# A change to a kernel

A Trainium2 kernel in raw Bass. Each change is traced through the code before it is run; then its result is given, and at the end why.

## The inputs

From the reference program:

~~~python
D_MODEL = 1024
BATCH = 1
SEQ = 256
DEPTH = 2
DEC_BATCH = 8
DEC_SEQ = 1
PAST_LEN = 2048
PAGE_SIZE = 128
MIX_DIM = 2 * D_MODEL
RWKV_DIM = MIX_DIM // 2
RWKV_HEAD = 64
RWKV_HEADS = RWKV_DIM // RWKV_HEAD
DECAY_LORA = 64
AAA_LORA = 64
GATE_LORA = 160
RWKV_PROJ = 3 * RWKV_DIM + DECAY_LORA + AAA_LORA + GATE_LORA
RWKV_GN_EPS = 64e-5
SC_DIM = MIX_DIM // 4
SC_WIDTH = 3
SC_PROJ = 3 * SC_DIM
SSM_DIM = MIX_DIM // 4
SSM_HEADDIM = 64
SSM_HEADS = SSM_DIM // SSM_HEADDIM
SSM_GROUPS = 2
SSM_STATE = 128
SSM_CONV = 4
SSM_CONV_DIM = SSM_DIM + 2 * SSM_GROUPS * SSM_STATE
SSM_PROJ = SSM_DIM + SSM_CONV_DIM + SSM_HEADS
SSD_CHUNK = 128
IN_COLS = RWKV_PROJ + SC_PROJ + SSM_PROJ
D_FF = 2816
NORM_EPS = 1e-6
kernel_name = 'hymba_rwkv7_shortconv_mamba2_macaron_step'
~~~

The reference program's inputs, by name, type and shape:

~~~text
x_prompt: float32 [1, 256, 1024]
x_sample: float32 [8, 1, 1024]
state_rwkv_shift: float32 [2, 8, 3360]
state_rwkv_wkv: float32 [2, 8, 16, 64, 64]
state_sc_buf: float32 [2, 8, 2, 512]
state_ssm_conv: float32 [2, 8, 3, 1024]
state_ssm: float32 [2, 8, 8, 64, 128]
norm_ffn1: float32 [2, 1024]
ffn1_w_in: float32 [2, 1024, 5632]
ffn1_w_out: float32 [2, 2816, 1024]
norm_mix: float32 [2, 1024]
w_in: float32 [2, 1024, 6440]
rwkv_mu: float32 [2, 3360]
rwkv_w0: float32 [2, 1024]
rwkv_w2: float32 [2, 64, 1024]
rwkv_a0: float32 [2, 1024]
rwkv_a2: float32 [2, 64, 1024]
rwkv_g2: float32 [2, 160, 1024]
rwkv_k_k: float32 [2, 1024]
rwkv_k_a: float32 [2, 1024]
rwkv_r_k: float32 [2, 16, 64]
rwkv_ln_w: float32 [2, 1024]
rwkv_ln_b: float32 [2, 1024]
sc_conv_w: float32 [2, 3, 512]
sc_norm: float32 [2, 512]
ssm_conv_w: float32 [2, 4, 1024]
ssm_conv_b: float32 [2, 1024]
ssm_dt_bias: float32 [2, 8]
ssm_A_log: float32 [2, 8]
ssm_D: float32 [2, 8]
ssm_norm: float32 [2, 512]
w_out: float32 [2, 2048, 1024]
norm_ffn2: float32 [2, 1024]
ffn2_w_in: float32 [2, 1024, 5632]
ffn2_w_out: float32 [2, 2816, 1024]
norm_final: float32 [1024]
~~~

## The kernel

This version passes the check below. Parts that the changes do not touch are left out, as marked.

~~~python
from contextlib import ExitStack
import numpy as np
import concourse.bass as bass
from concourse import mybir
F32 = mybir.dt.float32
F32R = mybir.dt.float32r
ALU = mybir.AluOpType
ACT = mybir.ActivationFunctionType
AX = mybir.AxisListType
P = 128
D = 1024
T = 256
NS = 8
N = T + NS
# ... lines 15 to 18 left out
HS = 64
RT = 8
RWKV_PROJ = 3 * D + 64 + 64 + 160
XT = 27
SC = 512
ST = SC // P
# ... lines 25 to 29 left out
NCH = T // C
# ... lines 31 to 35 left out
ROWS_A = (("norm_mix", 8), ("norm_ffn2", 8), ("rwkv_mu", 27), ("rwkv_w0", 8), ("rwkv_a0", 8),
          ("rwkv_k_k", 8), ("rwkv_k_a", 8), ("rwkv_r_k", 8), ("rwkv_ln_w", 8), ("rwkv_ln_b", 8))
# ... lines 38 to 45 left out
def shape_constants():
    i = np.arange(P)
    same = (i[:, None] // C) == (i[None, :] // C)
    parts = {}
# ... lines 50 to 55 stand in the diff
    def level_t(b):
        return (k // (2 * b) == j // (2 * b)) & (k % (2 * b) >= b) & (j % (2 * b) < b)
    parts["first"] = level_t(1) * 1.0
    parts["levels"] = np.concatenate([level_t(b) for b in LEVELS], 1) * 1.0
    t = np.arange(T)
    parts["neg"] = np.concatenate([np.where(t[None, :] >= i[:, None], 0.0, -1e30),
                                   np.where(i[None, :] >= i[:, None], 0.0, -1e30)], 1)
    parts["scan"] = np.tile((np.arange(C + 1) > 0) * 1.0, NCH)[None, :].repeat(P, 0)
    at, where = 0, {}
    for name, a in parts.items():
# ... lines 66 to 73 left out
class Part:
# ... lines 75 to 80 left out
    def finish(self):
        while self.slot is not None:
            self.slot = next(self.program, None)
# ... lines 84 to 92 left out
    def s(self, name):
        if name not in self.named:
            self.named[name] = self.sem(name)
        return self.named[name]
# ... lines 97 to 109 left out
class Stream:
# ... lines 111 to 147 left out
    def split_hi(self, act, n):
        if n >= len(self.halves):
            return
        p, _, w, k = self.halves[n]
        if p >= len(self.resident):
            act.wait_ge(self.loaded[(p - len(self.resident)) % self.raw_ring], self.landed[p])
        if n >= self.RING:
            act.wait_ge(self.used, n - self.RING + 1)
        act.activation(self.hi[n % self.RING][:, 0:k, 0:w], self._raw(n), ACT.Copy).then_inc(self.hi_ready, 1)
# ... lines 157 to 191 left out
class Env:
    def const(self, name):
        at, n = CONST_WHERE[name]
        return self.cst[:, at:at + n]
    def col(self, name, i=0, n=1):
        return self.cols[:, COL[name] + i:COL[name] + i + n]
class Norm(Follower):
    def __init__(self, st, env, tag, gain, bank, h_hi, h_lo, rs, sq, rt, x_ready=None):
        self.env, self.gain, self.bank, self.x_ready = env, gain, bank, x_ready
# ... lines 201 to 213 left out
    def act_square(self, act):
        if self.x_ready is not None:
            act.wait_ge(self.x_ready, KT)
        act.activation(self.sq[:], self.env.x[:], ACT.Square).then_inc(self.squared, 1)
    def dve_fold(self, dve):
        dve.wait_ge(self.squared, 1)
        for i, w in enumerate((4, 2, 1)):
            if i:
                dve.wait_ge(self.folded, i)
            dve.tensor_tensor(self.sq[:, 0:w], self.sq[:, 0:w], self.sq[:, w:2 * w], ALU.add).then_inc(self.folded, 1)
    def pe_mean(self, pe):
        pe.wait_ge(self.folded, 3)
        pe.matmul(self.env.ps[:, self.bank, 0:N], self.env.const("mean"), self.sq[:, 0], start=True, stop=True).then_inc(self.summed, 1)
# ... lines 227 to 238 left out
    def __init__(self, st, env, layer, x_ready=None):
        self.env, self.layer, self.x_ready = env, layer, x_ready
# ... lines 241 to 282 left out
class Ffn:
    def __init__(self, st, env, tag, ws, base, norm, place, bank_free, following=None, side=None, mean_after=1, h_made=False):
        self.env, self.ws, self.base, self.norm, self.bank_free = env, ws, base, norm, bank_free
# ... lines 286 to 300 left out
        ws, base, buf = self.ws, self.base, self.buf
# ... lines 302 to 329 left out
    def dve(self, dve):
        ws, base, buf, env, rs = self.ws, self.base, self.buf, self.env, self.norm.rs
# ... lines 332 to 361 left out
        for mt in range(KT):
# ... lines 363 to 372 left out
            dve.scalar_tensor_tensor(out=env.x[:, mt], in0=pr[:, mt % 2], scalar=0.5, in1=env.x[:, mt],
                                     op0=ALU.mult, op1=ALU.add).then_inc(self.x_added, 1)
# ... lines 375 to 389 left out
        ws, base, env, norm = self.ws, self.base, self.env, self.norm
# ... lines 391 to 419 left out
        self.env = env
# ... lines 421 to 456 left out
        env, ps = self.env, self.env.ps
# ... lines 458 to 472 left out
        env, ps = self.env, self.env.ps
# ... lines 474 to 548 left out
        self.env, self.d, self.x_ready = env, d, x_ready
# ... lines 550 to 554 left out
        env = self.env
# ... lines 556 to 561 left out
        env = self.env
# ... lines 563 to 569 left out
        env, ident = self.env, self.env.const("ident")
# ... lines 571 to 575 left out
        env, ident = self.env, self.env.const("ident")
# ... lines 577 to 596 left out
        env = self.env
# ... lines 598 to 605 left out
        env = self.env
# ... lines 607 to 614 left out
        env, y = self.env, self.d["y_prompt"][0].rearrange("(a p) f -> a p f", p=P)
# ... lines 616 to 643 left out
def front_stage(nc, env, mix, layer, d):
    with Stage(nc, f"front{layer}") as st:
        s, ps, at = st.s, env.ps, mix.place
        ident, mean, head = env.const("ident"), env.const("mean"), env.const("head")
# ... lines 648 to 665 left out
        ws = Stream(st, KT, pieces, halves, raw_ring=3, resident=env.first_raw, made=(env.first_hi, env.first_lo), on_dve={*range(0, base, 2), *range(1, len(halves), 2),
                                                                    *range(base + 4, base + 14, 2), *range(base + 26, base + 43, 2),
                                                                    *range(base + 48, base + H, 2)})
        order = [m for kind, m in tiles if kind in ("rwkv", "tail")]
# ... lines 670 to 708 left out
        with nc.Block() as block:
# ... lines 710 to 928 left out
            def _(dve):
# ... lines 930 to 976 left out
                def side(dve):
# ... lines 978 to 1010 left out
                    for c in range(2):
                        dve.tensor_tensor(xdt[:, c], ps[:, B + c, :].rearrange("p (h e) -> p h e", h=8),
                                          tok[:, 2 + c].unsqueeze(2).to_broadcast([P, 8, HS]), ALU.mult).then_inc(s("xdt_done"), 1)
                    for j in range(4):
                        yield 14 + 2 * j
                        for h in (2 * j, 2 * j + 1):
# ... lines 1017 to 1020 left out
                            dve.scalar_tensor_tensor(out=seg[:, h % 2, 0:T], in0=ps[:, A, c0:c0 + T], scalar=tok[:, 0, h:h + 1],
                                                     in1=neg[:, 0:T], op0=ALU.subtract, op1=ALU.add).then_inc(s("seg_done"), 1)
                            dve.scalar_tensor_tensor(out=seg[:, h % 2, T:384], in0=ps[:, A, c0 + P:c0 + T], scalar=tok[:, 1, h:h + 1],
                                                     in1=neg[:, T:384], op0=ALU.subtract, op1=ALU.add).then_inc(s("seg_done"), 1)
# ... lines 1025 to 1039 left out
                    for m in range(4):
                        dve.scalar_tensor_tensor(out=ym[:, m, 0:T], in0=xa[:, m, 0:T], scalar=env.dcol[:, m:m + 1],
                                                 in1=ps[:, B + m // 2, (m % 2) * T:(m % 2) * T + T], op0=ALU.mult,
                                                 op1=ALU.add).then_inc(s("y_done"), 1)
# ... lines 1044 to 1049 left out
                    for i in range(4):
# ... lines 1051 to 1055 left out
                        dve.wait_ge(s("u_done"), ST)
                        done = conv_prompt(dve, s("uconv"), acc[:, i, 0:T], u[:, i], lambda j: env.col("sc_conv_w", 4 * j + i), 3, done)
                    for m in range(4):
                        yield 28 + 2 * m + m // 2
                        if m == 3:
                            dve.wait_ge(s("sc_ms"), 1)
                            dve.tensor_scalar(sc_root[:], ps[:, EB, 0:N], D / SC, NORM_EPS, ALU.mult, ALU.add).then_inc(s("sc_read"), 1)
# ... lines 1063 to 1096 left out
                    for g in range(2):
                        dve.wait_ge(s("ssm_ms"), g + 1)
                        dve.tensor_scalar(root[:, g], ps[:, B + g, 0:N], D / 256, NORM_EPS, ALU.mult, ALU.add).then_inc(s("ssm_read"), 1)
                    def cumulate(p):
# ... lines 1101 to 1104 left out
                        dve.tensor_tensor_scan(mix.cum[:, p].rearrange("p c t -> p (c t)"), env.const("scan"),
                                               mix.cum[:, p].rearrange("p c t -> p (c t)"), 0.0, ALU.mult,
                                               ALU.add).then_inc(s("cum_sum"), 1)
# ... lines 1108 to 1178 left out
            def _(pe):
# ... lines 1180 to 1185 left out
                def side(pe):
# ... lines 1187 to 1286 left out
                    for slot in range(39, 51):
# ... lines 1288 to 1301 left out
                        if slot < 43:
                            for p in (2 * slot - 78, 2 * slot - 77):
# ... lines 1304 to 1308 left out
                                pe.matmul(ps[:, B + p % 2, 0:N], head, nrm[:, p], start=True, stop=True).then_inc(s("norm_ps"), 1)
                        for p in {44: (0, 1), 46: (2, 3), 49: (4, 5), 50: (6, 7)}.get(slot, ()):
# ... lines 1311 to 1315 left out
                            pe.matmul(ps[:, B + p % 2, 0:N], head, rk[:, p % 2], start=True, stop=True).then_inc(s("bonus_ps"), 1)
# ... lines 1317 to 1334 left out
    mix = Mix()
    with ExitStack() as ctx:
        aligned = lambda a: (a + 31) // 32 * 32
        xs_at, ys_at, mix.xs, mix.ys = env.xs_at, env.ys_at, env.xs, env.ys
        def rounded(name, address, first):
            return nc.alloc_sbuf_tensor_at(f"{name}_{layer}", [P, RT, N], F32R, offset=address + 4 * N * first)
        mix.short_hi, mix.short_lo = rounded("short_hi", xs_at, 8), rounded("short_lo", ys_at, 0)
        mix.y_hi, mix.y_lo = rounded("y_hi", xs_at, 16), rounded("y_lo", xs_at, 0)
# ... lines 1343 to 1360 left out
def back_stage(nc, env, mix, layer, d):
    LV, V = len(LEVELS), 5
    KK, DEC, MB, KEY, REC = range(V)
    with Stage(nc, f"back{layer}") as st:
        s, ps, at = st.s, env.ps, mix.place
# ... lines 1366 to 1368 left out
        pq = st.sb("decays", [P, 2, 2, NCH, C + 1])
# ... lines 1370 to 1391 left out
        rows = st.sb("sample_rows", [P, V, NS, HS])
        prod, outer = st.sb("prod", [P, NS, HS]), st.sb("outer", [P, 2, NS, HS])
        sav = st.sb("sample_sa", [P, NS])
        state, fin = st.sb("sample_wkv", [P, 2, NS, HS]), st.sb("final_state", [C, 2, P])
        r, k, v = mix.xs[:, 0:8], mix.xs[:, 8:16], mix.xs[:, 16:24]
        ident, cau, eye2 = env.const("ident"), env.const("cau2"), env.const("eye2")
        first, levels = env.const("first"), env.const("levels")
# ... lines 1399 to 1401 left out
        fout = d["p_wkv"][layer, 0].rearrange("(m h) i j -> m i h j", h=2)
        STEPS = 8
# ... lines 1404 to 1416 stand in the diff
            return sum(1 for (pair, j), n in copied.items() if j and n <= copied[p, i])
        def load_row(e, m, n):
            for h in range(2):
                e.dma_start(rows[half[h], n].rearrange("p b j -> p (b j)"),
# ... lines 1421 to 1427 stand in the diff
            for c in range(KT // 2):
                halves += [(len(pieces), off * P, P, KT) for off in range(2)]
# ... lines 1430 to 1433 left out
        ws = Stream(st, KT, pieces, halves, raw_ring=3, on_dve={*range(1, len(halves), 2), *range(OUT_HALVES + 4, len(halves), 2)}, buffers=(
            [at(f"out_raw{i}", o, [P, KT, 2 * P]) for i, o in enumerate((12288, 37760, 29184))],
            [at(f"out_hi{i}", o, [P, KT, P], F32R) for i, o in enumerate((0, 4096, 8192, 20736))],
            [at(f"out_lo{i}", o, [P, KT, P], F32R) for i, o in enumerate((24832, 63104, 67200, 71296))]))
# ... lines 1438 to 1448 left out
        with nc.Block() as block:
            @block.sync
            def _(sp):
# ... lines 1452 to 1454 left out
                for n in range(V):
                    sp.dma_start(row_mem[n].rearrange("f b j -> b f j"),
                                 flat[n * NS:(n + 1) * NS, 0:D].rearrange("b (f j) -> b f j", j=HS)).then_inc(s("scratch"), 16)
# ... lines 1458 to 1462 left out
                for m in range(RT):
# ... lines 1464 to 1467 left out
                    for n, used in ((KK, 1), (DEC, 3), (MB, 4), (KEY, 0), (REC, 7)):
                        if n == KEY:
                            sp.wait_ge(s("key_row_used"), m + 1)
                        else:
                            sp.wait_ge(s("step"), STEPS * m + used)
                        if m + 1 < RT:
                            load_row(sp, m + 1, n)
                        if n == KEY:
                            sp.wait_ge(s("step"), STEPS * m + 6)
# ... lines 1477 to 1489 left out
            def _(pool):
# ... lines 1491 to 1504 left out
                def level(p, i):
                    n = order_of[p, i]
                    if n >= 2:
                        pool.wait_ge(s("t1_ps"), n - 1)
                    pool.tensor_tensor(lev[:, n % 2], gm[:, p % 3, :, 0],
                                       levels[:, i * C:(i + 1) * C].unsqueeze(1).to_broadcast([P, 4, C]),
                                       ALU.mult).then_inc(s("lev_done"), 1)
                def key_row(m):
                    pool.wait_ge(s(f"row{KEY}_in"), 32 * (m + 1))
                    if m:
                        pool.wait_ge(s("step"), STEPS * (m - 1) + 6)
                    pool.tensor_tensor(outer[:, 1], rows[:, KEY], v[:, m, T:N].unsqueeze(2).to_broadcast([P, NS, HS]),
                                       ALU.mult).then_inc(s("key_row_used"), 1)
                def short_split_lo(q):
                    pool.wait_ge(s("short_hi"), q + 1)
                    c = slice(2 * q, 2 * q + 2)
                    pool.tensor_tensor(short_lo[:, c], mix.ys[:, c], short_hi[:, c].bitcast(F32), ALU.subtract).then_inc(s("short_lo"), 1)
                for g in range(RT + 1):
                    b = g - 1
                    if g < RT:
                        pool.wait_ge(s("masked"), 2 * g + 2)
                        if g >= 3:
# ... lines 1527 to 1539 stand in the diff
                    if b >= 0:
# ... lines 1541 to 1552 stand in the diff
                    ws.split_lo(pool, n)
                ffn.pool(pool)
            @block.scalar
            def _(act):
                def decays(p):
                    if p >= 3:
                        act.wait_ge(s("weighed"), 4 * (p - 2))
                    for i, sign in enumerate((-DECAY, DECAY)):
                        act.activation(pq[:, p % 2, i], mix.cum[:, p], ACT.Exp, scale=sign).then_inc(s("pq_done"), 1)
                def tokens(p, part):
                    act.wait_ge(s("tok_ps"), 2 * p + part + 1)
                    if part == 0:
                        act.activation(tok[:, p % 3, 0:2].rearrange("p a c f -> p (a c f)"), ps[:, GB, :], ACT.Copy).then_inc(s("tok_in"), 1)
                    else:
                        act.activation(tok[:, p % 3, 2].rearrange("p c f -> p (c f)"), ps[:, GB + 1, 0:T], ACT.Copy).then_inc(s("tok_in"), 1)
                        act.activation(rw[:, p % 2, :, 1].rearrange("p (h c) f -> p h c f", h=2),
                                       ps[:, GB + 1, T:2 * T].rearrange("p (c h f) -> p h c f", c=2, h=2), ACT.Copy).then_inc(s("tok_in"), 1)
                def t1_copy(p, i):
                    n = order_of[p, i]
                    act.wait_ge(s("t1_ps"), n + 1)
                    if n >= 2:
                        act.wait_ge(s("u_ps"), n - 1)
                    act.activation(t1[:, n % 2].rearrange("p q t -> p (q t)"), ps[:, T1B, 0:4 * C], ACT.Copy).then_inc(s("t1_in"), 1)
                def x_copy(p, i):
                    if i:
                        act.wait_ge(s("u_ps"), order_of[p, i - 1] + 1)
                    else:
                        act.wait_ge(s("x_ps"), p + 1)
                    act.activation(x[:, p % 2].rearrange("p q t -> p (q t)"), ps[:, XB + p % 2, 0:4 * C], ACT.Copy).then_inc(s("x_in"), 1)
                def rv_copy(p):
                    act.wait_ge(s("rv_ps"), p + 1)
                    act.activation(rw[:, p % 2, :, 0], ps[:, WB, 0:4 * C].rearrange("p (q f) -> p q f", q=4), ACT.Copy).then_inc(s("rv_in"), 1)
                def uw_copy(p):
                    act.wait_ge(s("uw_ps"), p + 1)
                    act.activation(uw[:].rearrange("p q a f -> p (q a f)"), ps[:, WB, :], ACT.Copy).then_inc(s("uw_in"), 1)
                def state_copy(p, c):
                    n = 4 * p + c
                    act.wait_ge(s("st_ps"), n + 1)
                    act.activation(state_at[:, c], ps[:, EB + c % 2, G0 + c // 2 * C:G0 + c // 2 * C + C], ACT.Copy,
                                   scale=cend[:, p, c:c + 1]).then_inc(s("st_in"), 1)
# ... lines 1593 to 1603 left out
                def short_split_hi(q):
                    c = slice(2 * q, 2 * q + 2)
                    if q == 0:
                        act.wait_ge(s("weighed"), 4 * (RT - 1))
# ... lines 1608 to 1617 stand in the diff
                def inverse_roots(first_pair, end, batch):
                    c = slice(first_pair, end)
# ... lines 1620 to 1624 left out
                def shift_rows(i):
                    w = min(4, XT - 4 * i) * P
                    act.wait_ge(s("shift_ps"), i + 1)
                    if i >= 4:
                        act.wait_ge(s(f"shift_stored{i % 4}"), 32)
                    act.activation(sh_rows[:, i % 4, 0:w], ps[0:9, SHIFT_BANK[i], 0:w], ACT.Copy).then_inc(s("shift_rows_done"), 1)
                def shift_store(i):
                    c = slice(512 * i, min(512 * i + 512, RWKV_PROJ))
                    w = c.stop - c.start
                    act.wait_ge(s("shift_rows_done"), i + 1)
                    act.dma_start(d["p_shift"][layer][0:1, c], sh_rows[0:1, i % 4, 0:w]).then_inc(s(f"shift_stored{i % 4}"), 16)
                    act.dma_start(d["s_shift"][layer][:, c], sh_rows[1:9, i % 4, 0:w]).then_inc(s(f"shift_stored{i % 4}"), 16)
# ... lines 1637 to 1641 left out
                act.wait_ge(s("cend"), 1)
                for g in range(RT + 2):
# ... lines 1644 to 1721 stand in the diff
                    if g == 1:
                        shift_rows(6)
                        shift_store(5)
                        shift_store(6)
                    if c >= 0:
                        state_copy(c, 3)
                        y_copy(c)
                    if g == RT - 1:
                        for i in range(4):
                            act.wait_ge(s(f"shift_stored{i}"), 32 if i == 3 else 64)
                        ws.split_hi(act, 0)
                        ws.split_hi(act, 1)
# ... lines 1734 to 1741 left out
                act.activation(v[:, EARLY:RT - 1], v[:, EARLY:RT - 1], ACT.Ln, bias=env.eps[:, 1:2], scale=1.0 / HS).then_inc(s("var_ln"), 1)
                final_copy(RT - 1)
                act.wait_ge(s("var_ps"), RT)
                act.activation(v[:, RT - 1], ps[:, WB, 0:N], ACT.Ln, bias=env.eps[:, 1:2], scale=1.0 / HS).then_inc(s("var_ln"), 1)
# ... lines 1746 to 1760 left out
            def _(dve):
                def mask(p, h):
                    dve.wait_ge(s("g_ps"), p + 1)
                    dve.tensor_tensor(gm[:, p % 3, 2 * h:2 * h + 2].rearrange("p c (a k) t -> p (c a) (k t)", a=2),
                                      ps[:, GB + h, :].rearrange("p (a t) -> p a t", a=4),
                                      cau[:].unsqueeze(1).to_broadcast([P, 4, 2 * C]), ALU.mult).then_inc(s("masked"), 1)
                def start(p):
                    dve.wait_ge(s("first_done"), p + 1)
                    dve.tensor_tensor(xt[:, p % 3], xt[:, p % 3], eye2.unsqueeze(1).to_broadcast([P, 4, C]),
                                      ALU.add).then_inc(s("start"), 1)
                def turn_blocks(p, i):
                    flat = lambda a: a.rearrange("p q t -> p (q t)")
                    dve.wait_ge(s("x_in"), copied[p, i])
                    dve.transpose(flat(xt[:, p % 3]), flat(x[:, p % 2])).then_inc(s("xt_in"), 1)
                def finish(p):
                    dve.wait_ge(s("u_ps"), order_of[p, 4] + 1)
                    dve.tensor_tensor(xt[:, p % 3], xt[:, p % 3], ps[:, XB + p % 2, 4 * C:8 * C].rearrange("p (q t) -> p q t", q=4),
                                      ALU.add).then_inc(s("xt_up"), 1)
                def transfer(p):
                    by_chunk = lambda a: a.rearrange("p (c o) t -> p o c t", o=2)
                    banks = lambda c0: ps[:, EB:EB + 2, c0:c0 + P].rearrange("p o (c t) -> p o c t", c=2)
                    dve.wait_ge(s("transfer_ps"), p + 1)
                    dve.tensor_tensor(by_chunk(carry[:]), banks(M0), eye2.unsqueeze(1).unsqueeze(1).to_broadcast([P, 2, 2, C]),
                                      ALU.add).then_inc(s("transfer_in"), 1)
                    dve.tensor_tensor(by_chunk(read[:]), banks(R0), by_chunk(a_r(p)[:, 1].rearrange("p (c t) -> p c t", t=C)),
                                      ALU.add).then_inc(s("transfer_in"), 1)
                wide = lambda a: a.unsqueeze(2).to_broadcast([P, NS, HS])
                def step(m, i):
                    st0, n = state[:, m % 2], STEPS * m + i
                    if n:
                        dve.wait_ge(s("step"), n)
# ... lines 1792 to 1803 left out
                    elif i == 4:
                        op = dve.tensor_tensor(st0, st0, outer[:, 0], ALU.add)
                    elif i == 5:
                        dve.wait_ge(s("key_row_used"), m + 1)
                        op = dve.tensor_tensor(st0, st0, outer[:, 1], ALU.add)
                    elif i == 6:
                        dve.wait_ge(s(f"row{REC}_in"), 32 * (m + 1))
                        op = dve.tensor_tensor(prod[:], st0, rows[:, REC], ALU.mult)
# ... lines 1812 to 1832 stand in the diff
                    dve.tensor_tensor(y_lo[:, p], r[:, p], y_hi[:, p].bitcast(F32), ALU.subtract).then_inc(s("y_lo"), 1)
                mask(0, 0)
# ... lines 1835 to 1880 stand in the diff
                        ws.split_lo(dve, 1)
# ... lines 1882 to 1885 left out
                for p in range(2, EARLY):
# ... lines 1887 to 1893 stand in the diff
                ws.split_lo(dve, 7)
# ... lines 1895 to 1899 left out
                for mt in range(KT):
# ... lines 1901 to 1905 left out
                    dve.tensor_tensor(env.x[:, mt], ps[:, OUT_BANK[mt], 0:N], env.x[:, mt], ALU.add).then_inc(s("x_added"), 1)
# ... lines 1907 to 1914 left out
            def _(pe):
                def turn(p, part):
                    pe.wait_ge(s("masked"), 2 * p + 1 + part)
                    src = [b_k(p)[:, 0], b_k(p)[:, 1]] if part == 0 else [v[:, p], a_r(p)[:, 0]]
                    for i, x0 in enumerate(src):
                        for cp in range(2):
                            at = (2 * i + cp) * P
                            mm = pe.transpose(ps[:, GB + part, at:at + P], x0[:, cp * P:(cp + 1) * P], ident)
                    mm.then_inc(s("tok_ps"), 1)
# ... lines 1924 to 1943 left out
                def turn_x(p):
                    pe.wait_ge(s("start"), p + 1)
                    if p == 0:
                        pe.wait_ge(s("turned"), 2)
                    elif p >= 2:
                        pe.wait_ge(s("xt_up"), p - 1)
                    for q in range(4):
                        for w in half:
                            mm = pe.matmul(ps[w, XB + p % 2, q * C:(q + 1) * C], xt[w, p % 3, q], eye2[w], start=q == 0, stop=False,
                                           skip_group_check=True)
                    mm.then_inc(s("x_ps"), 1)
                def level_t1(p, i):
                    n = order_of[p, i]
                    pe.wait_ge(s("lev_done"), n + 1)
                    pe.wait_ge(s("x_in"), copied[p, i])
                    if n:
                        pe.wait_ge(s("t1_in"), n)
                    blocks(T1B, 0, lev[:, n % 2], x[:, p % 2]).then_inc(s("t1_ps"), 1)
                def level_u(p, i):
                    n = order_of[p, i]
                    pe.wait_ge(s("t1_in"), n + 1)
                    if i:
                        pe.wait_ge(s("xt_in"), turned_blocks(p, i))
                    if i < LV - 1:
                        blocks(XB + p % 2, 0, xt[:, p % 3], t1[:, n % 2], False, i == LV - 2).then_inc(s("u_ps"), 1)
                    else:
                        blocks(XB + p % 2, 4 * C, t1[:, n % 2], xt[:, p % 3]).then_inc(s("u_ps"), 1)
                def gv(p):
                    if p == 0:
                        pe.wait_ge(s("shift_rows_done"), 1)
                    pe.wait_ge(s("masked"), 2 * p + 2)
                    pe.wait_ge(s("tok_in"), 3 * p + 2)
                    if p:
                        pe.wait_ge(s("uw_in"), p)
                    if p >= 2:
                        pe.wait_ge(s("var_in"), p - 1)
                    for q in range(4):
                        for w in half:
                            mm = pe.matmul(ps[w, WB, q * C:(q + 1) * C], gm[w, p % 3, q, 2], tok[w, p % 3, 2, q % 2, half[q // 2]],
                                           start=True, stop=True)
                    mm.then_inc(s("rv_ps"), 1)
                def solve(p):
                    pe.wait_ge(s("xt_up"), p + 1)
                    pe.wait_ge(s("rv_in"), p + 1)
                    pe.wait_ge(s("tok_in"), 3 * p + 3)
                    for q in range(4):
                        for w in half:
                            mm = pe.matmul(ps[w, WB, q * P:(q + 1) * P], xt[w, p % 3, q],
                                           rw[w, p % 2, q].rearrange("p a f -> p (a f)"), start=True, stop=True)
                    mm.then_inc(s("uw_ps"), 1)
# ... lines 1994 to 1998 left out
                def transfer(p):
# ... lines 2000 to 2048 left out
                def mean_of(p):
                    pe.wait_ge(s("y_in"), p + 1)
                    pe.wait_ge(s("step"), STEPS * (p + 1))
# ... lines 2052 to 2060 stand in the diff
                        pe.wait_ge(s("short_hi"), 4)
                        pe.wait_ge(s("short_lo"), 4)
# ... lines 2063 to 2087 left out
                for g in range(RT + 2):
                    b, c, p = g - 1, g - 2, g - 3
                    if 0 <= b < RT:
                        level_t1(b, 2)
# ... lines 2092 to 2159 stand in the diff
                variance_of(RT - 1)
                turn_final(RT - 1)
                short(6)
                short(7)
# ... lines 2164 to 2181 left out
        env = Env()
        env.cst = sb("cst", [P, sum(n for _, n in CONST_WHERE.values())])
        env.x = sb("x", [P, KT, N])
        env.eps = sb("eps", [P, 3])
        env.cols = sb("cols", [P, NCOLS])
        env.omu = sb("one_minus_mu", [P, XT])
        env.oka = sb("one_minus_ka", [P, RT])
        env.shift = sb("shift_state", [P, XT, NS])
        env.scb = sb("sc_state", [P, ST, 2 * NS])
        env.conv = sb("conv_state", [P, 8, 3 * NS])
        env.heads = sb("ssm_heads", [8, 5])
        env.dcol = sb("ssm_d", [P, 4])
        env.gains = sb("gains", [P, (DEPTH + 1) * KT])
        env.ps = ctx.enter_context(nc.psum_tensor("ps", [P, 8, 512], F32))
        env.xs_at = (nc.sbuf_base + 31) // 32 * 32
        env.xs = sb("xs", [P, XT, N])
        env.ys_at = (nc.sbuf_base + 31) // 32 * 32
        env.ys = sb("y_short", [P, MT - RT, N])
        carried = lambda name, at, cols, dt: nc.alloc_sbuf_tensor_at(name, [P, KT, cols], dt, offset=at)
        env.in_hi, env.in_lo = carried("in_h_hi", env.xs_at, N, F32R), carried("in_h_lo", env.xs_at + 4 * KT * N, N, F32R)
        env.first_hi = nc.alloc_sbuf_tensor_at("first_hi", [P, KT, P], F32R, offset=(nc.sbuf_base + 31) // 32 * 32 + ZONE + 72960)
        env.first_lo = carried("first_lo", env.xs_at + 8 * KT * N + 1056, 2 * P, F32R)
        env.fin_x, env.fin_sq = carried("fin_x", env.xs_at, N, F32), carried("fin_squares", env.xs_at + 4 * KT * N, N, F32)
        flat = lambda name, at, shape: nc.alloc_sbuf_tensor_at(name, shape, F32, offset=at)
        env.fin_sum = flat("fin_squares_sum", env.xs_at + 8 * KT * N, [P, N])
        env.fin_rows, env.fin_sample_rows = flat("fin_rows", env.xs_at + 8 * KT * N + 1056, [P, 2, D]), flat("fin_sample_rows", env.ys_at, [NS, D])
        env.fin_rs, env.fin_rt = flat("fin_rs", env.ys_at + 4 * D, [P, 4]), flat("fin_root", env.ys_at + 4 * D + 32, [P, 4])
        env.first_raw = [carried("first_raw0", env.xs_at + 8 * KT * N + 1056, 2 * P, F32), carried("first_raw1", env.ys_at, 2 * P, F32)]
# ... lines 2210 to 2230 left out
~~~

## The check

Each version is built for the chip and then run in the instruction-level simulator with its race detector on. The run must end, and the outputs must be finite and agree with the reference within bounds. A version can fail by a data race, a semaphore race, a deadlock, NaN or inf, wrong values, a read of memory that it has not written, or a refusal by the build. The simulator fills memory that was never written with NaN and refuses most reads of bytes that still belong to an earlier tile. The race detector takes semaphore waits and drains, with what follows from them, as order. Queue order serves between TensorE's matmuls and transposes, except in the row-tile case below; on another engine it does not order a compute instruction's write after an earlier compute instruction's read, whatever the distance. It also counts as data races, when nothing orders them, two engines on one PSUM bank and 32-partition quadrant, reads included; two matmuls from different row tiles of one tiling mode into one bank and quadrant; and two Pool instructions in which different Q7 cores both read or both write the same 16 partitions, the cores being counted from each operand's start partition. A wait on an engine's compute instruction covers its earlier compute instructions. Most reads of SBUF or PSUM bytes last written under another tensor's name are refused, padding included.

## Change 1, to the kernel above

~~~diff
--- before.py
+++ after.py
@@ -50,6 +50,7 @@
     parts["ident"] = np.eye(P)
     parts["mean"] = np.full((P, P), 1.0 / D)
     parts["head"] = same * 1.0
+    parts["centre"] = np.eye(P) - same / HS
     j, k = i[:, None] % C, np.arange(C)[None, :]
     parts["cau2"] = np.concatenate([j < k, j <= k], 1) * 1.0
     parts["eye2"] = (j == k) * 1.0
@@ -1404,13 +1405,13 @@
         M0, R0, G0, Y0 = 0, P, 2 * P, 3 * P
         order_of = {}
         for g in range(RT + 1):
-            order = [(g - 1, 2), (g, 0), (g - 1, 3), (g, 1), (g - 1, 4)]
+            order = [(g - 1, 2), (g - 1, 3), (g, 0), (g - 1, 4), (g, 1)]
             for pair, i in order:
                 if 0 <= pair < RT:
                     order_of[pair, i] = len(order_of)
         copied = {}
         for g in range(RT + 1):
-            for pair, i in [(g, 0), (g - 1, 3), (g, 1), (g - 1, 4), (g, 2)]:
+            for pair, i in [(g - 1, 3), (g, 0), (g - 1, 4), (g, 1), (g, 2)]:
                 if 0 <= pair < RT:
                     copied[pair, i] = len(copied) + 1
         def turned_blocks(p, i):
@@ -1421,7 +1422,7 @@
                             d["row_scratch"][n, 2 * m + h].rearrange("b j -> (b j)").unsqueeze(0).to_broadcast([C, NS * HS])
                             ).then_inc(s(f"row{n}_in"), 16)
         T1B, XB, GB, WB, EB = 0, 1, 3, 5, 6
-        head, dev = env.const("head"), r
+        head, centre = env.const("head"), env.const("centre")
         w_out = d["w_out"][layer].rearrange("(k p) c -> p k c", p=P)
         pieces, halves = [], []
         for kh in (1, 0):
@@ -1527,13 +1528,13 @@
                             pool.wait_ge(s("uw_ps"), g - 2)
                         pool.tensor_tensor(xt[:, g % 3], gm[:, g % 3, :, 0], first[:].unsqueeze(1).to_broadcast([P, 4, C]),
                                            ALU.mult).then_inc(s("first_done"), 1)
-                        level(g, 0)
                     if b >= 0:
+                        level(b, 2)
                         level(b, 3)
                     if g + 1 < RT:
                         weigh(g + 1)
                     if g < RT:
-                        level(g, 1)
+                        level(g, 0)
                     if g == RT - 1:
                         for q in range(3):
                             short_split_lo(q)
@@ -1541,12 +1542,12 @@
                         level(b, 4)
                     if g == RT:
                         ws.split_lo(pool, 2)
+                    if g < RT:
+                        level(g, 1)
                     if b >= 0:
                         key_row(b)
                     if g == RT - 1:
                         short_split_lo(3)
-                    if g < RT:
-                        level(g, 2)
                     if g == RT - 1:
                         ws.split_lo(pool, 0)
                 for n in range(4, OUT_HALVES, 2):
@@ -1608,10 +1609,10 @@
                         act.wait_ge(s("short_scaled"), 2 * ST)
                     act.activation(short_hi[:, c], mix.ys[:, c], ACT.Copy).then_inc(s("short_hi"), 1)
                 def square(p):
-                    act.wait_ge(s("dev_done"), p + 1)
+                    act.wait_ge(s("mean_ps"), p + 1)
                     if p == 0:
                         act.wait_ge(s("key_row_used"), 1)
-                    act.activation(v[:, p], dev[:, p], ACT.Square).then_inc(s("dev_sq"), 1)
+                    act.activation(v[:, p], ps[:, WB, 0:N], ACT.Square).then_inc(s("dev_sq"), 1)
                 def variance(p):
                     act.wait_ge(s("var_ps"), p + 1)
                     act.activation(v[:, p], ps[:, WB, 0:N], ACT.Copy).then_inc(s("var_in"), 1)
@@ -1644,78 +1645,80 @@
                     b, c, p = g - 1, g - 2, g - 3
                     if g == 0:
                         decays(1)
+                    if c >= 0:
+                        uw_copy(c)
                     if 0 <= b < RT:
                         t1_copy(b, 2)
                     if g == 1:
                         shift_rows(3)
-                    if c >= 0:
-                        uw_copy(c)
                     if g == RT + 1:
                         ws.split_hi(act, 4)
                         ws.split_hi(act, 5)
                     if c >= 1:
                         final_copy(c - 1)
+                    if g and g < RT:
+                        tokens(g, 0)
+                        tokens(g, 1)
+                    if 0 <= b < RT:
+                        x_copy(b, 3)
                     if g < RT:
                         x_copy(g, 0)
-                    if 0 <= b < RT:
-                        x_copy(b, 3)
-                    if g and g + 1 < RT:
-                        decays(g + 1)
+                    if g == 1:
+                        shift_rows(4)
                     if g == RT:
                         act.wait_ge(s("var_in"), EARLY)
                         act.activation(v[:, 0:EARLY], v[:, 0:EARLY], ACT.Ln, bias=env.eps[:, 1:2], scale=1.0 / HS).then_inc(s("var_ln"), 1)
                         inverse_roots(0, EARLY, 1)
                         ws.split_hi(act, 2)
+                    if 0 <= b < RT:
+                        t1_copy(b, 3)
+                    if p >= 0:
+                        square(p)
+                    if 0 <= b < RT:
+                        x_copy(b, 4)
+                    if g == RT - 1:
+                        short_split_hi(0)
+                        short_split_hi(1)
                     if g < RT:
                         t1_copy(g, 0)
                     if g == 0:
                         shift_rows(0)
                         shift_rows(1)
                         shift_rows(2)
+                        tokens(0, 0)
+                        tokens(0, 1)
+                    if c >= 0:
+                        state_copy(c, 0)
                     if g < RT:
-                        tokens(g, 0)
                         x_copy(g, 1)
                     if g < 2:
                         shift_store(3 * g)
-                        if g == 1:
-                            shift_rows(4)
-                    if g == RT - 1:
-                        short_split_hi(0)
-                        short_split_hi(1)
+                    if g + 2 < RT:
+                        decays(g + 2)
+                    if p >= 0:
+                        variance(p)
                     if 0 <= b < RT:
-                        t1_copy(b, 3)
-                    if g < RT:
-                        tokens(g, 1)
-                    if p >= 0:
-                        square(p)
-                    if 0 <= b < RT:
-                        x_copy(b, 4)
+                        t1_copy(b, 4)
+                    if c >= 0:
+                        state_copy(c, 1)
+                    if g == 1:
+                        shift_rows(5)
+                        shift_store(4)
                     if g == RT - 1:
                         short_split_hi(2)
                         short_split_hi(3)
                     if g == RT + 1:
                         ws.split_hi(act, 6)
+                    if g == RT:
+                        ws.split_hi(act, 3)
                     if g < RT:
                         t1_copy(g, 1)
-                    if c >= 0:
-                        state_copy(c, 0)
-                    if g == 1:
-                        shift_rows(5)
-                        shift_store(4)
-                    if g == RT:
-                        ws.split_hi(act, 3)
-                    if p >= 0:
-                        variance(p)
-                    if g < RT:
-                        x_copy(g, 2)
-                    if 0 <= b < RT:
-                        t1_copy(b, 4)
-                    if c >= 0:
-                        state_copy(c, 1)
                     if 0 <= b < RT:
                         rv_copy(b)
                     if c >= 0:
                         state_copy(c, 2)
+                    if g < RT:
+                        x_copy(g, 2)
                     if g == 0:
                         shift_store(1)
                         shift_store(2)
@@ -1812,21 +1815,16 @@
                     else:
                         op = dve.tensor_reduce(r[:, m, T:N], prod[:], AX.X, ALU.add)
                     op.then_inc(s("step"), 1)
-                def centre(p):
-                    dve.wait_ge(s("mean_ps"), p + 1)
-                    dve.scalar_tensor_tensor(out=dev[:, p], in0=ps[:, WB, 0:N], scalar=-1.0 / HS, in1=r[:, p],
-                                             op0=ALU.mult, op1=ALU.add).then_inc(s("dev_done"), 1)
                 def gated(p):
-                    dve.wait_ge(s("dev_done"), p + 1)
+                    dve.wait_ge(s("dev_sq"), p + 1)
                     dve.wait_ge(s("bonus_gated"), p + 1)
-                    dve.scalar_tensor_tensor(out=mix.g[:, p], in0=dev[:, p], scalar=env.col("rwkv_ln_w", p), in1=mix.g[:, p],
+                    dve.scalar_tensor_tensor(out=mix.g[:, p], in0=ps[:, WB, 0:N], scalar=env.col("rwkv_ln_w", p), in1=mix.g[:, p],
                                              op0=ALU.mult, op1=ALU.mult).then_inc(s("dev_gated"), 1)
                 def normed(p):
                     dve.wait_ge(s("rstd"), 1 if p < EARLY else 2)
                     dve.wait_ge(s("dev_gated"), p + 1)
                     dve.tensor_tensor(mix.g[:, p], mix.g[:, p], rstd[:, p], ALU.mult).then_inc(s("normed"), 1)
                     dve.wait_ge(s("normed"), p + 1)
-                    dve.wait_ge(s("dev_sq"), p + 1)
                     dve.tensor_tensor(r[:, p], mix.g[:, p], mix.bonus[:, p], ALU.add).then_inc(s("y_out"), 1)
                 def y_split_lo(p):
                     dve.wait_ge(s("y_hi"), p + 1)
@@ -1835,46 +1833,45 @@
                 mask(0, 1)
                 for g in range(RT + 2):
                     b, c, p = g - 1, g - 2, g - 3
+                    if 0 <= b < RT:
+                        turn_blocks(b, 2)
                     if g < RT:
                         start(g)
                     if 0 <= b < RT:
+                        step(b, 0)
+                    if c >= 0:
+                        transfer(c)
+                    if 0 <= b < RT:
                         turn_blocks(b, 3)
-                        step(b, 0)
+                        step(b, 1)
                     if g == RT + 1:
                         ws.split_lo(dve, 3)
-                    if c >= 0:
-                        transfer(c)
+                    if p >= 0:
+                        gated(p)
+                    if 0 <= b < RT:
+                        turn_blocks(b, 4)
+                        step(b, 2)
                     if g < RT:
                         turn_blocks(g, 1)
                     if 0 <= b < RT:
-                        step(b, 1)
-                    if p >= 0:
-                        centre(p)
+                        step(b, 3)
+                    if g + 1 < RT:
+                        mask(g + 1, 0)
+                        mask(g + 1, 1)
                     if 0 <= b < RT:
-                        step(b, 2)
-                        turn_blocks(b, 4)
-                        step(b, 3)
-                    if p >= 0:
-                        gated(p)
-                    if g < RT:
-                        turn_blocks(g, 2)
+                        step(b, 4)
+                        step(b, 5)
+                        finish(b)
                     if g < 4:
                         for m in (2 * g, 2 * g + 1):
                             dve.scalar_tensor_tensor(out=mix.bonus[:, m], in0=mix.bonus[:, m], scalar=env.col("rwkv_ln_b", m),
                                                      in1=mix.g[:, m], op0=ALU.add, op1=ALU.mult).then_inc(s("bonus_gated"), 1)
-                    for i in range(3) if g == 0 else range(3, 2 * ST) if g == 1 else ():
+                    for i in range(2 * g, 2 * g + 2) if g < ST else ():
                         gain = env.col("sc_norm", i) if i < ST else env.col("ssm_norm", i - ST)
                         factor = sc_root[:] if i < ST else root[:, (i - ST) // 2]
                         dve.scalar_tensor_tensor(out=mix.ys[:, i], in0=mix.ys[:, i], scalar=gain, in1=factor,
                                                  op0=ALU.mult, op1=ALU.mult).then_inc(s("short_scaled"), 1)
                     if 0 <= b < RT:
-                        step(b, 4)
-                    if g + 1 < RT:
-                        mask(g + 1, 0)
-                        mask(g + 1, 1)
-                    if 0 <= b < RT:
-                        step(b, 5)
-                        finish(b)
                         step(b, 6)
                         step(b, 7)
                     if g == RT - 1:
@@ -1887,7 +1884,6 @@
                     normed(p)
                 y_split_lo(0)
                 y_split_lo(1)
-                centre(RT - 1)
                 gated(RT - 1)
                 for p in range(2, EARLY):
                     y_split_lo(p)
@@ -2052,9 +2048,10 @@
                     pe.wait_ge(s("uw_in"), min(p + 2, RT))
                     if p:
                         pe.wait_ge(s("var_in"), p)
-                    pe.matmul(ps[:, WB, 0:N], head, r[:, p], start=True, stop=True).then_inc(s("mean_ps"), 1)
+                    pe.matmul(ps[:, WB, 0:N], centre, r[:, p], start=True, stop=True).then_inc(s("mean_ps"), 1)
                 def variance_of(p):
                     pe.wait_ge(s("dev_sq"), p + 1)
+                    pe.wait_ge(s("dev_gated"), p + 1)
                     pe.matmul(ps[:, WB, 0:N], head, v[:, p], start=True, stop=True).then_inc(s("var_ps"), 1)
                 def short(mt, part=None):
                     if mt == 0:
@@ -2092,68 +2089,70 @@
                     if g == 1:
                         shift_turn(3)
                         shift_turn(4)
-                    if c >= 0:
-                        solve(c)
                     if c >= 1:
                         turn_final(c - 1)
-                    if g == RT + 1:
-                        short(2)
-                    if g < RT:
-                        turn_x(g)
+                    if g and g < RT:
+                        turn(g, 0)
+                        turn(g, 1)
+                    if g == RT:
+                        short(0)
                     if 0 <= b < RT:
                         level_u(b, 2)
                     if g < RT:
-                        level_t1(g, 0)
-                        turn(g, 0)
-                    if g == RT:
-                        short(0)
+                        turn_x(g)
                     if c >= 0:
                         transfer(c)
+                    if g == RT + 1:
+                        short(2)
+                    if 0 <= b < RT:
+                        level_t1(b, 3)
                     if p >= 0:
                         mean_of(p)
+                    if 0 <= b < RT:
+                        level_u(b, 3)
                     if g < RT:
-                        level_u(g, 0)
-                    if 0 <= b < RT:
-                        level_t1(b, 3)
-                    if g < RT:
-                        turn(g, 1)
+                        level_t1(g, 0)
+                    if g == 0:
+                        turn(0, 0)
+                        turn(0, 1)
                     if g == RT + 1:
                         short(3)
                     if c >= 0:
                         own_outputs(c)
-                    if 0 <= b < RT:
-                        level_u(b, 3)
-                    if g < RT:
-                        level_t1(g, 1)
-                    if c >= 0:
                         own_states(c)
                     if g == 1:
                         shift_turn(5)
                         shift_turn(6)
-                    if p >= 0:
-                        variance_of(p)
-                    if g == RT:
-                        short(1)
                     if g < RT:
-                        level_u(g, 1)
+                        level_u(g, 0)
                     if 0 <= b < RT:
                         level_t1(b, 4)
                     if c >= 0:
                         chunk(c, 1)
+                    if g == RT:
+                        short(1)
                     if g + 1 < RT:
                         gram(g + 1)
+                    if p >= 0:
+                        variance_of(p)
                     if 0 <= b < RT:
-                        gv(b)
+                        level_u(b, 4)
+                    if g < RT:
+                        level_t1(g, 1)
                     if g == RT + 1:
                         short(4, range(0, 3))
                     if c >= 0:
                         chunk(c, 2)
+                    if 0 <= b < RT:
+                        gv(b)
+                    if g < RT:
+                        level_u(g, 1)
                     if g == RT + 1:
                         short(4, range(3, 6))
-                    if 0 <= b < RT:
-                        level_u(b, 4)
                     if c >= 0:
                         chunk(c, 3)
+                    if 0 <= b < RT:
+                        solve(b)
                 short(4, range(6, 8))
                 mean_of(RT - 1)
                 short(5)
~~~

### Trace

1. The hunks, in the diff's order.
 - `parts["centre"]`: 128 new fp32 constant columns, 512 bytes per partition.
 - `order_of` and `copied`: new orders for the inverse levels.
 - `centre = env.const("centre")` replaces `dev`.
 - Pool: `level(b, 2)` moves to iteration g=b+1, and `level(g, 0)` goes behind `weigh(g + 1)`.
 - ACT: `square` reads `ps[:, WB, 0:N]` after `mean_ps`. Copies are reordered, and `decays(g + 2)` is issued in iteration g.
 - DVE: `centre(p)` is removed, `gated` reads WB, and `normed` loses its `dev_sq` wait. Steps, masks and the scaling loop are reordered.
 - PE: `mean_of` multiplies by `centre`, `variance_of` gains a `dev_gated` wait, and `solve(b)` moves to the end of iteration b+1.

2. Do the level counts match the queues? For g=1, `order_of` continues with (0,2), (0,3), (1,0), (0,4), (1,1), after (0,0)=0 and (0,1)=1, so n runs 2 to 6. Pool issues exactly these. PE `level_t1` gives (b,2), (b,3), (g,0), (b,4), (g,1), and `level_u` and `t1_copy` follow the same order. At g=8 only (7,2), (7,3), (7,4) remain on all three. The counts agree.

3. Do `x_in` and `xt_in` match? ACT issues x_copy (b,3), (g,0), (b,4), (g,1), (g,2), as in `copied`. With j>0 that gives (b,3), (b,4), (g,1), (g,2). DVE turns (b,2), (b,3), (b,4), (g,1) in each iteration, so (g,2) opens the next one and the sequence is identical. `turned_blocks` therefore names the right count.

4. Can `x` or `xt` be overwritten early? `x_copy(p, i)` waits for `u_ps` of level i-1. That `level_u` follows `level_t1` of the same level on PE and, above level 0, had waited for `xt_in`, which covers the DVE read of `x`. `x_copy(g, 0)` waits for `x_ps`, behind `start(g)`, which DVE issues after pair g-2's last turn and `finish`. Pool's write of `xt[g%3]` keeps its `uw_ps` wait of g-2, which covers `solve(g-3)`.

5. WB is bank 5. Iteration g=3 has p=0, c=1, b=2.
 - `mean_of(0)` waits for `uw_in` 2, given by `uw_copy(1)` at the head of this ACT iteration.
 - `square(0)` waits for `mean_ps` 1 and reads WB.
 - `gated(0)` waits for `dev_sq` 1, so the DVE read follows the ACT read. The bank rule, reads included, is met.
 - `variance_of(0)` waits for `dev_sq` 1 and `dev_gated` 1 before overwriting.
 - `variance(0)` raises `var_in` to 1, and `gv(2)` waits for `var_in` p-1 = 1.
 - `solve(2)` waits for `rv_in` 3.
 - At g=8, `gv(7)` waits for `var_in` 6, which is p=5. The tail's `mean_of(7)` waits for `uw_in` 8 and `var_in` 7.
 WB is handed over by a semaphore each time.

6. Does the formula hold? `r - sum(r)/64` equals `(I - same/HS)` applied to r. The matrix is symmetric and 1/64 is exact in fp32. `8*C` columns fill one 512-column bank (`4 * C:8 * C`), so C is 64, the head size. `gated` has one PSUM tensor input and one SBUF input, which is legal for VectorE; the Trainium skill's PSUM page permits one PSUM tensor input.

7. `normed` overwrites `r[:, p]`, which PE read in `mean_of`. It waits for `dev_gated` p+1, which followed `dev_sq`, which followed `mean_ps`. The removed wait is implied. `mix.g` is written in place under the same semaphores.

8. Could `decays(g + 2)` overwrite `pq` slot g%2 before `weigh(g)` has read it? It comes after `x_copy(g, 0)`, which waits for `x_ps`, then `start(g)`, then `first_done`, then `masked` 2g+2, then `gram(g)`, which needs the weighed operands. For g=0 Pool's loop issues no `weigh(0)`, so there is no such read. The `weighed` wait is 4g, reachable from Pool work of earlier iterations. No race and no cycle follow from the printed lines.

9. Is there a cycle in a middle iteration?
 - PE `level_u(b, 2)` needs `turn_blocks(b, 2)`, first on DVE.
 - `level_t1(b, 3)` needs `x_copy(b, 3)`, which needs only `level_u(b, 2)`; ACT's earlier tokens need `turn(g, ·)`, ahead on PE.
 - `gated(p)` on DVE needs `square(p)`, behind `t1_copy(b, 3)`, which is behind nothing later on DVE.
 - `variance_of(p)` needs `gated(p)`, which has no wait on later PE work.
 - `mask(g + 1, ·)` needs `gram(g + 1)`, ahead of `variance_of`.
 - `finish(b)` needs `level_u(b, 4)`, whose `t1_copy` follows `variance(p)`.
 - `solve(b)` needs `finish(b)` and `rv_copy(b)`; neither waits for it.
 PE `level_t1(g, 0)` now depends on `weigh(g + 1)`, whose ring guards are left out.

10. Buffers around the moved `solve` and `turn`: `tokens(g, 1)` writes `rw[g%2]`; its last reader `solve(g-2)` was issued in PE iteration g-1, before `turn(g, 1)` raised `tok_ps`. `tok[g%3]` was last read by pair g-3's `own_states` in that iteration too. `uw_copy(c)` waits for `solve(c)`, issued after `own_states(c-1)`, the last reader of `uw`.

11. Formerly `level_t1(g, 0)`, waiting on an `x_in` raised after `final_copy(c - 1)`, stood before `turn(g, 0)` and `transfer(c)`. Now `turn(g, 0)` can run right after `turn_final(c - 1)`, and `transfer(c)` no longer stands behind `level_t1(g, 0)`. If that transpose uses GB or EB without its own wait, the copy could be hit. Its bank and the guards of `transfer` are left out. If it uses T1B, `level_t1(b, 3)` waits for `x_copy(b, 3)`, which follows `final_copy`.

12. Shift rows: `shift_rows(4)` needs `shift_store(0)` and row 5 needs store 1, both from g=0. Row 6 needs store 2, also g=0. `SHIFT_BANK` is left out.

13. Scaling: i takes 2g, 2g+1 for g=0..3, eight in all, which meets `short_scaled` 8 long before g=7. `sc_root` and `root` stay live until g=3; their placement is left out.

14. Tail: `gated(7)` follows `y_split_lo(1)`, as the old `centre(7)` did. The old ACT square also depended on that point, so ACT's first two splits stand before it. `variance_of(7)` then finds `dev_gated` 8. No new cycle appears.

15. The new constant costs 512 bytes and the total cannot be formed. Its loading lines are left out, but `CONST_WHERE` is built by iterating over `parts`.

16. Weighing: the riskiest new access is the DVE read of WB in `gated`, closed by `dve.wait_ge(s("dev_sq"), p + 1)` before it and `pe.wait_ge(s("dev_gated"), p + 1)` after it. What remains is a possible race over `turn_final`'s bank or another order formerly implied by the old issue order. The printed lines show no fault, so a pass is forecast.

Verdict before the run: it passes the check (chance of passing: 66 in 100).

### Result

The version deadlocked.

~~~text
DeadlockException: Deadlock detected!
simulate(): machine quiescent with 11 timeline(s) still parked — deadlock:
  Core 0: PL waits for ACT, ACT waits for PE, PE waits for PL.
  Core 0: PL is stuck at I-6517 (TensorTensor, kernel.py:1522): back0_short_hi (Sem221) is 2 and must be >= 3. ACT I-6966 (Activation, kernel.py:1610) would add 1, but comes 4 instructions after I-6960, where ACT is stuck; 1 more instruction would add to it.
  Core 0: ACT is stuck at I-6960 (Activation, kernel.py:1618): back0_var_ps (Sem194) is 4 and must be >= 5. PE I-10014 (Matmult, kernel.py:2055) would add 1, but comes 14 instructions after I-9998, where PE is stuck; 3 more instructions would add to it.
  Core 0: PE is stuck at I-9998 (EventSemaphore, just before kernel.py:1937): back0_lev_done (Sem226) is 35 and must be >= 36. PL I-6519 (TensorTensor, kernel.py:1510) would add 1, but comes 1 instruction after I-6517, where PL is stuck; 4 more instructions would add to it.
  Core 0: DVE is stuck at I-7787 (TensorTenso
~~~

## Trying a fix

Pool is stuck at short_hi 2, needing 3: `short_split_lo(2)` in g=7. ACT raises it in `short_split_hi(2)`, behind its stuck `variance(4)`, needing `var_ps` 5. PE issues `variance_of(4)` behind its stuck `level_t1(6, 4)`, needing `lev_done` 36. `order_of` gives (6,4)=35, so Pool's `level(6, 4)` must raise it, but that stands behind `short_split_lo(2)`. The DVE line is cut. The change put `level_t1(b, 4)` before `variance_of(p)` on PE and `variance(p)` before `short_split_hi(2)` on ACT, which closed the circle. One repair is to let `level(6, 4)` run before Pool waits for the third split. Moving it ahead of the three splits leaves the new ACT and PE orders intact. `short_split_lo(3)` already stands behind it.

~~~diff
--- before.py
+++ after.py
@@ -1536,9 +1536,9 @@
                     if g < RT:
                         level(g, 0)
+                    if b >= 0:
+                        level(b, 4)
                     if g == RT - 1:
                         for q in range(3):
                             short_split_lo(q)
-                    if b >= 0:
-                        level(b, 4)
                     if g == RT:
                         ws.split_lo(pool, 2)
~~~

`level(6, 4)` waits only for `t1_ps` 34, raised by `level_t1(6, 3)`, so `lev_done` reaches 36 and PE reaches `variance_of(4)`. `level(7, 1)` and `key_row(6)` still follow the splits, but nothing that `short_split_hi(2)` needs stands behind them. The level counts stay unchanged. The remaining risk is a fault hidden until now in g=8, g=9 or the tail, such as a bank or placed buffer whose guard is left out. Chance of passing: 77 in 100.

The patched version passed the check.

The pass confirms that `level(6, 4)` ahead of the three splits ends the deadlock, and it reports no second fault; the patched version was not run on a chip. It cures the fault, adds no wait, and keeps the new ACT and PE orders. It gives up splits ahead of `level(6, 4)`. The cause names too few moves: `t1_copy(b, 4)`, now also ahead of `short_split_hi(2)`, closes a cycle whatever the place of `variance_of(p)`.

## Why change 1 failed

The rule that decides the case, read from the code, is that a blocked wait holds everything behind it on its queue, so a producer must not stand behind a wait that needs its own result. The Trainium skill's PSUM page makes ScalarE and GpSimdE queues strict FIFO and keeps matmuls in program order, so a chip would hang too (not run).

Before the change, ACT issued `short_split_hi(2)` ahead of both `variance(p)` and `t1_copy(b, 4)`.

The trace in hindsight. Step 9 went wrong. It asked "Is there a cycle in a middle iteration?" and never walked g = 7, where Pool and ACT gain the short splits. It passed `variance_of(p)` because `gated(p)` "has no wait on later PE work", but did not note that `variance_of(p)` itself now stands behind `level_t1(b, 4)`, which waits for Pool.

Step 2 compared only the level order on the queues. Step 1 left out that ACT's `short_split_hi(2)` moved behind `variance(p)` and `t1_copy(b, 4)`. The diff prints `for q in range(3):` with `short_split_lo(q)` before `level(b, 4)`, and the wait is printed as `pool.wait_ge(s("short_hi"), q + 1)`. With `t1_copy`'s `act.wait_ge(s("t1_ps"), n + 1)` the cycle shows, so step 16's "The printed lines show no fault" was false.

Step 11 left a possible race over `turn_final`'s bank. The patched version leaves that order as it was and passed, so no such race was reported. Step 13 has a small slip beside the fault: the scaling loop last reads `sc_root` at g = 1, and only `root` is read until g = 3.

To carry over. When a change reorders several in-order queues, walk each iteration that has its own conditional work (here g == RT - 1) and, for every wait, list what now stands ahead of its producer on the producer's queue.
